# A change to a kernel

A Trainium2 kernel in raw Bass. Each change is traced through the code before it is run; then its result is given, and at the end why.

## The inputs

From the reference program:

~~~python
D_MODEL = 1024
BATCH = 1
SEQ = 256
DEPTH = 2
DEC_BATCH = 8
DEC_SEQ = 1
PAST_LEN = 256
PAGE_SIZE = 128
F32 = jnp.float32
EPS = 1e-6
POOL_WIDTH = D_MODEL // 4
POOL_GROUPS = 4
POOL_GROUP_WIDTH = POOL_WIDTH // POOL_GROUPS
POOL_WINDOWS = (2, 4, 8, 16)
POOL_PREV = max(POOL_WINDOWS) - 1
DIFF_HEADS = 4
DIFF_HEAD_DIM = D_MODEL // 16
DIFF_V_DIM = 2 * DIFF_HEAD_DIM
QK_WIDTH = DIFF_HEADS * 2 * DIFF_HEAD_DIM
ATTN_WIDTH = DIFF_HEADS * DIFF_V_DIM
Q_BLOCK = 128
SSM_WIDTH = D_MODEL // 4
SSM_GROUP_CH = 16
SSM_GROUPS = SSM_WIDTH // SSM_GROUP_CH
SSM_STATE = 64
DT_MIN = 0.001
DT_MAX = 0.1
IN_WIDTH = POOL_WIDTH + 2 * QK_WIDTH + ATTN_WIDTH + SSM_WIDTH
MIX_WIDTH = POOL_WIDTH + ATTN_WIDTH + SSM_WIDTH
NUM_BUCKETS = 32
MAX_EXACT = NUM_BUCKETS // 2
MAX_DISTANCE = 128
N_EXPERTS = 64
TOP_K = 8
N_EXPERT_GROUPS = 8
TOPK_GROUPS = 4
D_EXPERT = D_MODEL // 4
D_SHARED = D_EXPERT
ROUTED_SCALE = 2.5
kernel_name = 'hybrid_pool_diffattn_s5_moe_step'
~~~

The reference program's inputs, by name, type and shape:

~~~text
x_prompt: float32 [1, 256, 1024]
x_sample: float32 [8, 1, 1024]
cache_k: float32 [21, 2, 128, 4, 128]
cache_v: float32 [21, 2, 128, 4, 128]
state_pool: float32 [8, 2, 15, 256]
state_ssm_re: float32 [8, 2, 16, 64]
state_ssm_im: float32 [8, 2, 16, 64]
page_table: int32 [8, 2]
c_prompt: float32 [1, 1024]
c_sample: float32 [8, 1024]
rel_bias: float32 [32, 4]
w_ada: float32 [2, 1024, 6144]
b_ada: float32 [2, 6144]
norm1_g: float32 [2, 1024]
norm2_g: float32 [2, 1024]
final_g: float32 [1024]
w_in: float32 [2, 1024, 2048]
w_out: float32 [2, 1024, 1024]
pool_w: float32 [2, 4, 64, 64]
pool_scale: float32 [2, 256]
lam_q1: float32 [2, 64]
lam_k1: float32 [2, 64]
lam_q2: float32 [2, 64]
lam_k2: float32 [2, 64]
subln_g: float32 [2, 128]
ssm_a_re: float32 [2, 16, 64]
ssm_a_im: float32 [2, 16, 64]
ssm_log_dt: float32 [2, 16]
ssm_b_re: float32 [2, 16, 64, 16]
ssm_b_im: float32 [2, 16, 64, 16]
ssm_c_re: float32 [2, 16, 16, 64]
ssm_c_im: float32 [2, 16, 16, 64]
ssm_d: float32 [2, 256]
glu_w: float32 [2, 256, 256]
glu_b: float32 [2, 256]
router_w: float32 [2, 1024, 64]
router_bias: float32 [2, 64]
exp_w_gate: float32 [2, 64, 1024, 256]
exp_w_up: float32 [2, 64, 1024, 256]
exp_w_down: float32 [2, 64, 256, 1024]
shared_w_gate: float32 [2, 1024, 256]
shared_w_up: float32 [2, 1024, 256]
shared_w_down: float32 [2, 256, 1024]
~~~

## The kernel

This version passes the check below. Parts that the changes do not touch are left out, as marked.

~~~python
import math
import numpy as np
import concourse.bass as bass
from concourse import mybir
F32 = mybir.dt.float32
I32 = mybir.dt.int32
U32 = mybir.dt.uint32
ACT = mybir.ActivationFunctionType
ALU = mybir.AluOpType
AX = mybir.AxisListType
P = 128
D = 1024
KD = D // P
DEPTH = 2
NP_ = 256
NS = 8
T = NP_ + NS
NC = 1 + NS
EPS = 1e-6
POOL_W, HEADS, HD, VD = 256, 4, 64, 128
# ... lines 21 to 28 left out
PAST, PAGE = 256, 128
PAGES = PAST // PAGE
ROWS = NS * HEADS * 2
# ... lines 32 to 36 left out
ADA_SEGS, IN_SEGS, OUT_SEGS = 6 * D // 256, IN_W // 256, D // 256
WIDE_ADA, WIDE_IN = ADA_SEGS // 2, IN_SEGS // 2
ADA_FIRST = 4
ADA_IN = {ADA_FIRST: 5, ADA_FIRST + 1: 8, ADA_FIRST + 2: 11}
ADA_ATTN = ADA_FIRST + len(ADA_IN)
ADA_RING = ADA_ATTN + 1
ADA_LOAD = {ADA_FIRST: 1, ADA_FIRST + 1: 2, ADA_FIRST + 2: 3, ADA_FIRST + 3: 4}
WIDE_OUT = WIDE_IN + WIDE_ADA - ADA_RING
WIDE_SHARED = WIDE_OUT + 1
WIDE_FILLS = WIDE_SHARED + 1
NARROW_OUT = 2 * (ADA_RING - ADA_FIRST)
# ... lines 48 to 83 left out
K_LAM = K_BKT + PAST + 1
# ... lines 85 to 93 left out
def shape_constants():
# ... lines 95 to 106 left out
    row = np.arange(ROWS)
# ... lines 108 to 111 left out
    n = np.arange(PAST + 1)
    large = 16 + (np.log(np.maximum(n, 1).astype(np.float32) / 16) / math.log(8.0) * 16).astype(np.int32)
    bucket = np.where(n < 16, n, np.minimum(large, 31))
    c[bucket, K_BKT + PAST - n] = 1.0
# ... lines 116 to 134 left out
    def __init__(self, sem, per_layer, first=0):
        self.sem, self.per_layer, self.first = sem, per_layer, first
# ... lines 137 to 142 left out
        self.eng, self.sem, self.made = eng, sem, 0
# ... lines 144 to 151 left out
def program(nc, a, out):
# ... lines 153 to 170 left out
    mixT = sb("mixT", [P, KD, T])
# ... lines 172 to 177 left out
    oT = sb("oT", [P, HEADS, T])
    rowsP = sb("rowsP", [P, 4, 512])
    biasT = sb("biasT", [P, HEADS, NP_])
    biasS = sb("biasS", [ROWS, PAST + 1])
    scratch = sb("scratch", [P, 4224])
# ... lines 183 to 207 left out
    decS = sb("decS", [P, PAGES, ROWS])
    prodm = sb("prodm", [P, NS, HEADS, 2])
    qk = sb("qk", [P, NS, HEADS])
    aps = sb("aps", [ROWS, NS])
# ... lines 212 to 225 left out
    ps = keep(nc.psum_tensor("ps", [P, 8, 512], F32))
    skew = nc.dram_tensor("skew", (HEADS * P * BUCKET_COLS,), F32, kind="Internal").ap()
    hrows = nc.dram_tensor("hrows", (T, D), F32, kind="Internal").ap()
    yrows_k = nc.dram_tensor("yrows_k", (T * TOPK, D), F32, kind="Internal").ap()
    sgate = nc.dram_tensor("sgate", (NS, TOPK), F32, kind="Internal").ap()
    ident = cst[:, K_ID:K_ID + P]
    ones = cst[:, K_ONE:K_ONE + P]
    half = cst[:, K_HALF:K_HALF + 2]
    kspare = hT[:, :, :].rearrange("p k t -> p (k t)")[:, 0:2 * PAGES * 512].rearrange("p (j g n) -> p j g n", j=2, g=PAGES)
    kpages = [kbuf[:, 0], kbuf[:, 1], kspare[:, 0], kspare[:, 1]]
    vpages = [vbuf[:, 0], vbuf[:, 1], vbuf[:, 2], vbuf[:, 3], *kpages]
    xrows = projT[:, :, :].rearrange("p a b -> p (a b)")[:, 0:4 * D].rearrange("p (a b) -> p a b", a=4)
    skews = scratch[:, 0:HEADS * BUCKET_COLS].rearrange("p (h i) -> p h i", h=HEADS)
    modrow = scratch[:, 0:1024].rearrange("p (a b) -> p a b", a=2)
    modrow_late = placed("modrow_late", "cosT", 0, [P, 4, 512], F32)
    prod = scratch[:, 0:1024].rearrange("p (g n) -> p g n", g=PAGES)
    sbuf_s = scratch[:, 0:1024].rearrange("p (n m k) -> p n m k", n=2, m=2)
    sbuf_p = scratch[:, 1024:2048].rearrange("p (n m k) -> p n m k", n=2, m=2)
    sbuf_w = scratch[:, 2048:2560].rearrange("p (n k) -> p n k", n=2)
    sbuf_w0 = scratch[:, 2560:2816]
    sbuf_wT = scratch[:, 2816:3840].rearrange("p (n k q) -> p n k q", n=2, k=2)
    vflat = vbuf[:, :, :, :].rearrange("p a g n -> p (a g n)")
    ang = vflat[:, 0:4 * 512].rearrange("p (a j t) -> p a j t", a=4, j=2)
    osq = vflat[:, 0:HEADS * T].rearrange("p (h t) -> p h t", h=HEADS)
    od = vflat[:, 2 * HEADS * T:2 * HEADS * T + 512]
    oroot = vflat[:, HEADS * T:HEADS * T + T]
    rot = scratch[:, 0:3072].rearrange("p (a j t) -> p a j t", a=6, j=2)
    hs = scratch[:, 3072:3072 + 4 * T].rearrange("p (r j t) -> p r j t", r=2, j=2)
    yv = scratch[:, 3072:3072 + 2 * T].rearrange("p (a t) -> p a t", a=2)
    zv = scratch[:, 3072 + 2 * T:3072 + 4 * T].rearrange("p (a t) -> p a t", a=2)
# ... lines 256 to 263 stand in the diff
    span = 2 * (PREV + NP_)
    ue, win_a, win_b = (vflat[:, 2048 + n * span:2048 + (n + 1) * span].rearrange("p (c t) -> p c t", c=2) for n in range(3))
    pooled = mixT[:, 0:2, :]
    act_sh = scratch[:, 0:2 * T].rearrange("p (f t) -> p f t", f=2)
    scT = scratch[0:NE, 2 * T:3 * T]
    PICK = 3 * T
    pick_b = scratch[:, PICK:PICK + 3 * TOPK * BLOCKS].rearrange("p (t k b) -> p t k b", t=3, k=TOPK)
    ROW = PICK + 3 * TOPK * BLOCKS
    pick_a = [scratch[:, ROW:ROW + TOPK * P].rearrange("p (k r) -> p k r", k=TOPK),
              oT[:, :, :].rearrange("p a b -> p (a b)")[:, 0:TOPK * P].rearrange("p (k r) -> p k r", k=TOPK)]
    order = placed("order", "bbT", 0, [P, 3, NE], F32)
    spare_upto = placed("spare_upto", "bbT", 3 * NE, [P, NE], F32)[:, :]
    spare_e = placed("spare_e", "bbT", 4 * NE, [P, SPARE], F32)[:, :]
    kept = scratch[:, ROW + TOPK * NE:ROW + TOPK * NE + 3 * NE].rearrange("p (t e) -> p t e", t=3)
    gate_of = scratch[:, ROW:ROW + TOPK * NE].rearrange("p (k e) -> p k e", k=TOPK)
    spare_is = scratch[:, PICK:PICK + SPARE * NE].rearrange("p (o e) -> p o e", o=SPARE)
    silu, act, actT = (scratch[:, PICK + 256 * n:PICK + 256 * n + 256].rearrange("p (n f) -> p n f", n=2) for n in range(3))
    raw_at = [("vbuf", 0), ("kbuf", 0), ("wide", 0), ("projT", 0), ("wide", 2 * SEG)]
    raw = [placed(f"raw{n}", of, first, [P, 2, SEG], F32) for n, (of, first) in enumerate(raw_at)]
    down_at = [("narrow", 0), ("mixT", 0), ("narrow", SEG), ("hT", 0)]
    dn = [placed(f"dn{n}", of, first, [P, 2, D], F32) for n, (of, first) in enumerate(down_at)]
    xg = [placed(f"xg{n}", "cosT", 512 * n, [P, 512], F32) for n in range(NX)]
    xTs = [placed(f"xTs{n}", "oT", 512 * n, [P, 4, P], F32) for n in range(2)]
    ytok = [placed(f"ytok{n}", "rowsP", 512 * n, [P, 512], F32) for n in range(NY)]
    htok = placed("htok", "projT", 0, [P, 3, D], F32)
    idx_x = placed("idx_x", "decS", 0, [P, BLOCKS], U32)
    idx_y = placed("idx_y", "stS", 0, [P, BLOCKS], U32)
    idx_w = placed("idx_w", "prodm", 0, [P, SPARE], U32)
    gk = placed("gk", "prodm", SPARE, [P, 3, TOPK], F32)
    gsel = placed("gsel", "qk", 0, [NS * TOPK, NS], F32)
    gflat = placed("gflat", "qk", NS, [NS * TOPK, 1], F32)
    shared_p = rowsP[:, :, :].rearrange("p a b -> p (a b)").rearrange("p (c t) -> p c t", c=KD)
    shared_s = i0t[:, 0]
    ysum = [placed("ysum0", "cosT", 0, [P, D], F32), placed("ysum1", "rowsP", D, [P, D], F32)]
    ysam = placed("ysam", "rowsP", 0, [NS * TOPK, D], F32)
    ypart_at = [("narrow", 0), ("narrow", SEG), ("vbuf", 0), ("vbuf", SEG), ("mixT", 0), ("hT", 0), ("kbuf", 0), ("sinT", 0)]
# ... lines 300 to 336 left out
    ada_loaded = [sig(f"ada_loaded{q}", 32) for q in range(ADA_FIRST)]
    x_part = sig("x_part", KD)
    ada_made = sig("ada_made", 12)
    ada_copied = sig("ada_copied", 12)
    ada_turned = sig("ada_turned", 12)
    ada_late = sig("ada_late", WIDE_ADA - ADA_FIRST)
# ... lines 343 to 357 left out
    dec_pv = sig("dec_pv", NS)
    scored = sig("scored", 2 * HEADS)
    biased_ready = sig("biased_ready", 2 * HEADS)
    negmax = sig("negmax", 2 * HEADS)
# ... lines 362 to 364 left out
    w_copied = sig("w_copied", 2 * HEADS)
    pv_made = sig("pv_made", HEADS)
    pv_copied = sig("pv_copied", HEADS)
# ... lines 368 to 382 left out
    gelu_ready, glu_gate = sig("ssm_scalar", 2).parts()
    pool_sample, st_ready, y_ready, ssm_mixed, dec_scored, dec_max, comb_ready, w32_ready, o_ready, o_var, o_root = \
# ... lines 385 to 449 left out
    def modrow_at(q):
        if q < ADA_FIRST:
            return modrow[:, q % 2, :]
        return rowsP[:, 2 + q % 2, :] if q in ADA_IN else modrow_late[:, q % 4, :]
# ... lines 454 to 507 left out
    def _(sp):
# ... lines 509 to 514 left out
        def wait_wide(layer, f):
            if f < 2:
                sp.wait_ge(ada_made.sem, ada_made.by(layer, (2, 4)[f]))
            elif f < WIDE_IN + 2:
# ... lines 519 to 521 left out
        def wide_fill(layer, f):
            ada, win = a["w_ada"][layer], a["w_in"][layer]
            wait_wide(layer, f)
            for j in range(2):
                w, s = (win, ORDER[4 * f + 2 * j] // 2) if f < WIDE_IN else (ada, 2 * (f - WIDE_IN + ADA_RING) + j)
# ... lines 527 to 530 left out
        def narrow_ada(layer, q):
            if q > ADA_FIRST:
                sp.wait_ge(ada_made.sem, ada_made.by(layer, q))
            elif layer == 0:
# ... lines 535 to 547 left out
        for q in range(ADA_FIRST):
            early_ada(0, q)
        for layer in range(DEPTH):
            wout = a["w_out"][layer]
            for f in range(WIDE_OUT):
# ... lines 553 to 556 left out
                for q in range(ADA_FIRST, ADA_RING):
# ... lines 558 to 572 left out
            def gate_up(n):
# ... lines 574 to 576 left out
                elif n == 1:
                    sp.wait_ge(ada_late.sem, ada_late.by(layer, WIDE_ADA - ADA_FIRST))
                    sp.wait_ge(ssm_mixed.sem, ssm_mixed.by(layer, 1))
                elif n == 2:
                    sp.wait_ge(out_first_used.sem, out_first_used.by(layer, 1))
                elif n == 3:
                    sp.wait_ge(hrows_stored.sem, hrows_stored.by(layer, 48))
                elif n == 4:
# ... lines 585 to 590 left out
            def down(n):
# ... lines 592 to 594 left out
                elif n == 1:
                    sp.wait_ge(out_made.sem, out_made.by(layer, KD))
                elif n == 2:
                    sp.wait_ge(sh_down.sem, sh_down.by(layer, KD))
                elif n == 3:
# ... lines 600 to 620 left out
            if layer + 1 < DEPTH:
                for q in range(ADA_FIRST):
# ... lines 623 to 641 left out
    def _(pool):
# ... lines 643 to 648 left out
        gp.memset(skews[:, :, PAST + 1:], NEG)
# ... lines 650 to 666 left out
        for layer in range(DEPTH):
# ... lines 668 to 674 left out
            pool.wait_ge(ada_made.sem, ada_made.by(layer, ADA_FIRST))
# ... lines 676 to 710 left out
            for n, name in enumerate(("k_prompt", "v_prompt")):
                o = out[name].rearrange("b l s h d -> b l s (h d)")
                for t in range(2):
                    store(o[0, layer, P * t:P * t + P, :], rowsP[:, 2 * n + t, :])
# ... lines 715 to 787 left out
    def _(pe):
        mm = nc.tensor.matmul
        def turn(dst, src, n):
            return nc.tensor.transpose(dst, src, ident[0:n, 0:n])
        def times_one(dst, src, n):
            return mm(dst, src, ident[0:n, 0:n], start=True, stop=True)
# ... lines 794 to 802 left out
        for h in range(HEADS):
            mm(ps[:, 4 + h, 0:PAST + 1], relbw[:, h, :], cst[0:32, K_BKT:K_BKT + PAST + 1],
# ... lines 805 to 810 left out
        mm(ps[0:ROWS, 2, 0:PAST + 1], relbs[:, :, :, :].rearrange("p a b c -> p (a b c)"),
           cst[0:32, K_BKT:K_BKT + PAST + 1], start=True, stop=True).then_inc(start_ready, 1)
        def warm(bank, n):
            for _ in range(n):
                mm(ps[:, bank, 0:NP_], ones, cst[:, 0:NP_], start=True, stop=True, skip_group_check=True)
        def sum_square(bank, parts, layer, k, done):
            pe.wait_ge(parts.sem, parts.by(layer, k + 1))
            ins = mm(ps[:, bank, 0:T], ones, hT[:, k, :], start=k == 0, stop=k == KD - 1, skip_group_check=True)
# ... lines 819 to 823 left out
        def ada(layer, q, bank):
            if q < ADA_FIRST:
                pe.wait_ge(ada_loaded[q].sem, ada_loaded[q].by(layer, 32))
                w = early_at(layer, q)
            elif q < ADA_RING:
                for j in range(2):
                    pe.wait_ge(*narrow_at(layer, 2 * (q - ADA_FIRST) + j))
                w = narrow
            else:
                f = q - ADA_RING + WIDE_IN
                pe.wait_ge(*wide_at(layer, f))
                w = wide[:, f % 2]
            seg = w.rearrange("p j (k n) -> p k j n", k=KD)
            for n in range(KD // 4):
                for g in range(4):
                    ins = mm(ps[32 * g:32 * g + 32, bank, :], condT[:, 2 * g + n, :], seg[:, 2 * g + n],
                             start=n == 0, stop=n == KD // 4 - 1, skip_group_check=True, tile_position=(0, 32 * g))
            ins.then_inc(ada_made.sem, 1)
        def ada_turn(layer, q, bank, first):
            pe.wait_ge(ada_copied.sem, ada_copied.by(layer, q + 1))
            rows_ = modrow_at(q)
            for j in range(4):
                ins = mm(ps[:, bank, first + NC * j:first + NC * j + NC], rows_[:, P * j:P * j + P], cst[:, K_SUM:K_SUM + NC],
                         start=True, stop=True)
            ins.then_inc(ada_turned.sem, 1)
        def ada_early(layer):
            for q in range(ADA_FIRST):
                if q >= 2:
                    pe.wait_ge(ada_copied.sem, ada_copied.by(layer, q - 1))
                ada(layer, q, q % 2)
                if q >= 1:
                    ada_turn(layer, q - 1, 2, 4 * NC * (q - 1))
                if (layer, q) == (0, 1):
                    turn_mid(0, 7)
            ada_turn(layer, ADA_FIRST - 1, 2, 4 * NC * (ADA_FIRST - 1))
# ... lines 859 to 875 left out
        for layer in range(DEPTH):
            def W(s, k=1):
                pe.wait_ge(s.sem, s.by(layer, k))
            warm(5, 7 if layer > 0 else 4)
            def drive(p):
                if p >= 1:
                    W(bu_used, p)
                for j in range(2):
# ... lines 884 to 886 left out
                    if j == 0:
                        for r in range(2):
                            ins = mm(ps[:, 6, NS * (2 * r + j):NS * (2 * r + j) + NS], bbT[rows_, r, c // 4, :], u[:, NP_:T],
                                     start=True, stop=True, skip_group_check=True, tile_position=(32 * (c % 4), 0))
                        ins.then_inc(bu_first.sem, 1)
                    for r in range(2):
                        mm(ps[:, 2 + j, NP_ * r:NP_ * r + NP_], bbT[rows_, r, c // 4, :], u[:, 0:NP_],
                           start=True, stop=True, skip_group_check=True, tile_position=(32 * (c % 4), 0))
                W(bu_first, p + 1)
                for r in range(2):
                    ins = mm(ps[:, 6, NS * (2 * r + j):NS * (2 * r + j) + NS], bbT[rows_, r, c // 4, :], u[:, NP_:T],
                             start=True, stop=True, skip_group_check=True, tile_position=(32 * (c % 4), 0))
                ins.then_inc(bu_made.sem, 1)
            def read_out(p):
                W(hs_ready, p + 1)
                for j in range(2):
                    c = 2 * p + j
                    cols = slice(32 * (c % 4), 32 * (c % 4) + 32)
                    for r in range(2):
                        ins = mm(ps[cols, 4 + c // 4, 0:T], cT[:, r, c // 4, cols], hs[:, r, j, :],
# ... lines 907 to 909 left out
            def mix_pool(c):
# ... lines 911 to 916 left out
                mm(ps[:, 7, 0:T], poolw[:, c, :], pooled[:, c, :], start=True, stop=True).then_inc(pool_made.sem, 1)
# ... lines 918 to 925 left out
            for i, c in enumerate(ORDER):
# ... lines 927 to 932 left out
                for k in range(KD):
                    if i == 0:
                        W(h_ready, 1 + k)
                    ins = mm(ps[:, i % 2, 0:T], w[:, k, P * (i % 2):P * (i % 2) + P], hT[:, k, :],
                             start=k == 0, stop=k == KD - 1)
                ins.then_inc(proj_made.sem, 1)
                for q in ADA_IN:
                    if i == ADA_IN[q]:
                        if q > ADA_FIRST:
                            W(ada_late, q - ADA_FIRST)
                        ada(layer, q, 5)
                    elif i == ADA_IN[q] + 1:
                        ada_turn(layer, q, 5, 0)
# ... lines 946 to 957 left out
                elif i == 2:
# ... lines 959 to 961 left out
                elif i == 4:
                    drive(1)
                elif i == 5:
# ... lines 965 to 967 left out
                elif i == 8:
                    drive(2)
                elif i == 9:
                    mix_pool(0)
                elif i == 10:
                    read_out(1)
                    mix_pool(1)
                elif i == 12:
                    drive(3)
                    W(pool_mixed, 2)
                    W(proj_copied, 12)
                    turn_rows(C_K, 0, 7)
                elif i == 13:
                    W(ada_late, len(ADA_IN))
                    read_out(2)
                    W(rows_out, 1)
                    turn_rows(C_K, 1, 7)
            W(proj_copied, PROJ)
            turn_samples(C_Q, HEADS, 0)
            W(rows_out, 2)
            turn_rows(C_V, 0, 7)
            turn_rows(C_V, 1, 1)
            read_out(3)
            W(rows_out, 3)
            turn_samples(C_K, HEADS, 0)
            W(bu_used, SC // 2)
            W(rows_out, 4)
            turn_samples(C_V, HEADS, 7)
            W(rows_out, 5)
            turn_samples(C_POOL, 2, 1)
            W(rows_out, 6)
            for c in range(2):
                ins = turn(ps[0:PREV, 0, P * c:P * c + P], projT[:, c, NP_ - PREV:NP_], P)
            ins.then_inc(rows_made.sem, 1)
            W(st_ready)
# ... lines 1003 to 1011 stand in the diff
                mm(ps[:, 2 + b % 2, :], selb[:, b, :], rowsS[:, 0:512], start=True, stop=True)\
                    .then_inc(q_spread.sem, 1)
                if b == 1:
                    W(gelu_ready)
                    for c in range(2):
# ... lines 1017 to 1029 stand in the diff
            mm(ps[0:ROWS, 6, PAST:PAST + 1], prodm[:, :, :, :].rearrange("p a b c -> p (a b c)"), ones[:, 0:1],
               start=True, stop=True).then_inc(dec_turned.sem, 1)
            def scores(n):
                h, i = n // 2, n % 2
                keys = P * (i + 1)
                if n >= 2:
                    W(biased_ready, n - 1)
                for m in range(2):
                    rows_ = slice(HD * m, HD * m + HD)
                    ins = mm(ps[:, 2 - 2 * i + m, 0:keys], projT[rows_, C_Q + h, P * i:P * i + P],
                             projT[rows_, C_K + h, 0:keys], start=True, stop=True, skip_group_check=True)
# ... lines 1041 to 1057 stand in the diff
                for g in range(PAGES):
                    ins = mm(ps[32 * j:32 * j + 32, 5, :], w32[:, g, b, :], vpages[b][:, g, :], start=b < 4 and g == 0,
                             stop=j > 0 and b >= 4 and g == PAGES - 1, skip_group_check=True, tile_position=(0, 32 * j))
                if b == NS - 1:
                    ins = mm(ps[0:32, 5, :], wself[:, :], rowsS[:, 1024:1536], start=False, stop=True, skip_group_check=True,
                             tile_position=(0, 0))
# ... lines 1064 to 1106 stand in the diff
                         skip_group_check=True, tile_position=(0, 32 * h))
            ins.then_inc(o_sums.sem, 1)
            out_order = [0, 1, 6, 7, 2, 3, 4, 5]
            def out_part(c, ks):
                s = c // 2
                w = (wide[:, WIDE_OUT % 2, 0] if s == 0 else narrow[:, (s - 1) % 2]).rearrange("p (k n) -> p k n", k=KD)
                for k in ks:
                    if c == 0 and k in out_order[4:]:
                        W(attn_mixed, k - 1)
                    ins = mm(ps[:, c % 4, 0:T], w[:, k, P * (c % 2):P * (c % 2) + P], mixT[:, k, :],
                             start=k == out_order[0], stop=k == out_order[-1])
                    if (c, k) == (2, out_order[4]):
                        ins.then_inc(out_first_used.sem, 1)
                return ins
            W(pool_mixed, 2)
            W(ssm_mixed)
            W(biased_ready, 2 * HEADS)
            for c in range(4):
                if c % 2 == 0:
                    pe.wait_ge(*(wide_at(layer, WIDE_OUT) if c == 0 else narrow_at(layer, NARROW_OUT)))
                out_part(c, out_order[:4])
                if c == 1:
                    W(o_root)
                    for h in range(HEADS):
                        mm(ps[:, 4 + h, 0:T], ones[32 * h:32 * h + 1, :], oroot[32 * h:32 * h + 1, :], start=True, stop=True,
                           skip_group_check=True, tile_position=(32 * h, 0)).then_inc(o_spread.sem, 1)
            for c in range(4):
                out_part(c, out_order[4:]).then_inc(out_made.sem, 1)
            for c in range(4, KD):
                if c % 2 == 0:
# ... lines 1137 to 1140 left out
            warm(7, 6)
            for k in range(KD):
                W(h_ready, KD + 1 + k)
                ins = mm(ps[0:NE, 5, 0:T], rw[:, k, :], hT[:, k, :], start=k == 0, stop=k == KD - 1)
# ... lines 1145 to 1162 left out
            for f in range(4):
                w = wide[:, 1, f // 2].rearrange("p (k n) -> p k n", k=KD)
                for k in range(KD):
                    ins = mm(ps[:, f, 0:T], w[:, k, P * (f % 2):P * (f % 2) + P], hT[:, k, :], start=k == 0, stop=k == KD - 1)
                if f in (1, 3):
                    ins.then_inc(sh_made.sem, 1)
                if f == 0:
                    W(chosen_ready)
                    before = cst[:, K_BEFORE:K_BEFORE + P]
                    for t in range(4):
                        dst = ps[:, 6, NE * t:NE * t + NE]
                        for u in range(min(t, 2) + 1):
                            ins = mm(dst, before if u == t else ones, chosen[:, u, :], start=u == 0, stop=u == t, skip_group_check=True)
                        if t == 3:
                            ins = mm(dst, ones[0:NS, :], chosen[0:NS, 2, :], start=False, stop=True, skip_group_check=True)
                    ins.then_inc(places_made.sem, 1)
            for t in range(3):
                n = P if t < 2 else NS
                W(picks_ready, t + 1)
                for k in range(TOPK):
                    ins = mm(ps[:, 6, 256:256 + BLOCKS], pick_a[t % 2][0:n, k, :], pick_b[0:n, t, k, :],
# ... lines 1184 to 1189 left out
            for c in range(KD):
                if c >= 3:
                    W(sh_copied, c - 2)
                for k in range(2):
                    ins = mm(ps[:, (4, 5, 7)[c % 3], 0:T], w[:, k, P * c:P * c + P], act_sh[:, k, :], start=k == 0, stop=k == 1)
# ... lines 1195 to 1202 left out
            def gate_up(n):
# ... lines 1204 to 1206 left out
                for k in range(KD):
                    for h in range(2):
                        ins = mm(ps[64 * h:64 * h + 64, 2 + n % 2, 0:256], xTs[n % 2][:, k % 4, 64 * (k // 4):64 * (k // 4) + 64],
                                 w[:, k, h], start=k == 0, stop=k == KD - 1, skip_group_check=True, tile_position=(0, 64 * h))
                ins.then_inc(gu_made.sem, 1)
            def down(n):
# ... lines 1213 to 1218 left out
                for j in range(2):
                    for h in range(2):
                        ins = mm(ps[64 * h:64 * h + 64, 5 + n % 2, :], actT[:, n % 2, 64 * j:64 * j + 64],
# ... lines 1222 to 1249 left out
            for c in range(KD):
                ins = mm(ps[:, c, NP_:T], ysam[:, P * c:P * c + P], gsel[:, :], start=True, stop=True, skip_group_check=True)
# ... lines 1252 to 1254 left out
            warm(7, 6)
# ... lines 1256 to 1273 left out
    def _(se):
        act_ = nc.scalar.activation
# ... lines 1276 to 1280 left out
        for h in range(HEADS):
            se.wait_ge(start_ready, KD + h + 1)
            act_(skews[:, h, 0:PAST + 1], ps[:, 4 + h, 0:PAST + 1], ACT.Copy).then_inc(start_copied_a, 1)
        quarter = sm[:, 0:1]
        def square(parts, done, layer):
            for k in range(KD):
                se.wait_ge(parts.sem, parts.by(layer, k + 1))
                act_(hT[:, k, :], xT[:, k, :], ACT.Square).then_inc(done.sem, 1)
        def ada_copy(layer, q, bank):
            se.wait_ge(ada_made.sem, ada_made.by(layer, q + 1))
            if q >= ADA_ATTN:
                se.wait_ge(ada_turned.sem, ada_turned.by(layer, q - 3))
            elif q >= 2:
                se.wait_ge(ada_turned.sem, ada_turned.by(layer, q - 1))
            act_(modrow_at(q), ps[:, bank, :], ACT.Copy).then_inc(ada_copied.sem, 1)
# ... lines 1296 to 1334 left out
        for q in range(ADA_FIRST):
            ada_copy(0, q, q % 2)
        sines(0, 0)
        for layer in range(DEPTH):
            def W(s, k=1):
                se.wait_ge(s.sem, s.by(layer, k))
            def ada_columns(q, bank, first):
                W(ada_turned, q + 1)
                act_(modT[:, 4 * q:4 * q + 4, :], ps[:, bank, first:first + 4 * NC].rearrange("p (a b) -> p a b", b=NC),
                     ACT.Copy).then_inc(ada_late.sem, 1)
# ... lines 1345 to 1348 left out
            rows_to = [(rowsP[:, 0, :], ps[:, 7, :]), (rowsP[:, 1, :], ps[:, 7, :]), (rowsS[:, 0:512], ps[0:NS, 0, :]),
                       (rowsP[:, 2, :], ps[:, 7, :]), (rowsP[:, 3, :], ps[:, 1, :]), (rowsS[:, 512:1024], ps[0:NS, 0, :]),
                       (rowsS[:, 1024:1536], ps[0:NS, 7, :]), (rowsS[:, 1536:1792], ps[0:NS, 1, 0:256]),
                       (poolrow[:, :], ps[0:PREV, 0, 0:256])]
            def copy_rows(n):
                W(rows_made, n + 1)
                act_(rows_to[n][0], rows_to[n][1], ACT.Copy).then_inc(rows_out.sem, 1)
            for i, c in enumerate(ORDER):
                W(proj_made, i + 1)
                act_(projT[:, c, :], ps[:, i % 2, 0:T], ACT.Copy).then_inc(proj_copied.sem, 1)
                for q in ADA_IN:
                    if i == ADA_IN[q]:
                        ada_copy(layer, q, 5)
                    elif i == ADA_IN[q] + 1:
                        ada_columns(q, 5, 0)
                if layer > 0 and i == 0:
                    sines(layer, 0)
                if i == 2:
                    sines(layer, 1)
                if i == 1:
                    W(b_turned)
                    act_(bbT[:, :, :, :].rearrange("p a b c -> p (a b c)"), ps[:, 7, :], ACT.Copy).then_inc(cb_copied.sem, 1)
                elif i == 7:
                    sines(layer, 2)
                    if layer == 0:
                        prepare_lam(0)
                elif i in (9, 10):
                    n = i - 9
                    W(pool_made, n + 1)
                    act_(mixT[:, n, :], ps[:, 7, 0:T], ACT.Copy, scale=pT[:, R_PS + n:R_PS + n + 1]).then_inc(pool_mixed.sem, 1)
                elif i == 12:
                    sines(layer, 3)
                    se.wait_ge(cache_stored, layer + 1)
                    copy_rows(0)
                elif i == 13:
                    copy_rows(1)
            for n in range(2, 9):
                copy_rows(n)
            W(st_turned)
            act_(strow[0:2 * SC, 0, :], ps[0:2 * SC, 6, 0:P], ACT.Copy)
            act_(strow[:, 1, :], ps[:, 6, P:2 * P], ACT.Copy).then_inc(st_copied.sem, 1)
            W(y_ready)
            act_(zv, yv, ACT.Gelu_apprx_tanh).then_inc(gelu_ready.sem, 1)
            W(glu_made)
            for c in range(2):
                ins = act_(gv[:, c, :], ps[:, 4 + c, 0:T], ACT.Sigmoid, bias=pT[:, R_GB + c:R_GB + c + 1])
# ... lines 1395 to 1407 stand in the diff
                for m in range(2):
                    ins = act_(sbuf_p[:, n % 2, m, 0:keys], sbuf_s[:, n % 2, m, 0:keys], ACT.Exp,
                               bias=sm[:, 12 + 2 * (n % 2) + m:13 + 2 * (n % 2) + m],
                               accum_out=sm[:, 16 + 2 * (n % 2) + m:17 + 2 * (n % 2) + m])
                ins.then_inc(probs.sem, 1)
            def turned(n):
                h, i = n // 2, n % 2
                W(w_turned, n + 1)
                if h >= 2:
                    W(pv_made, h - 1)
                act_(sbuf_wT[:, h % 2, 0:i + 1, P * i:P * i + P],
                     ps[:, 6, 0:P * (i + 1)].rearrange("p (t q) -> p t q", t=i + 1), ACT.Copy)\
# ... lines 1420 to 1446 stand in the diff
            act_(oroot, oroot, ACT.Sqrt).then_inc(o_sd.sem, 1)
            W(pool_prompt)
            for k in range(KD):
                W(out_added, k + 1)
                act_(hT[:, k, :], xT[:, k, :], ACT.Square).then_inc(squares_2.sem, 1)
            W(ssm_mixed)
            W(var_ready, 2)
            root()
            shift(layer, KD, 24)
            def copy_x(n):
                W(x_turned, n + 1)
                if n == 0:
                    W(table_made, 3)
                elif n >= 2:
                    W(gu_made, n - 1)
                act_(xTs[n % 2][:, :, :].rearrange("p k r -> p (k r)"), ps[:, n % 2, :], ACT.Copy).then_inc(x_copied.sem, 1)
            W(logits)
            act_(scT, ps[0:NE, 5, 0:T], ACT.Sigmoid).then_inc(scores_sig.sem, 1)
            for t in range(3):
                n = P if t < 2 else NS
                for g in range(2):
                    W(htok_made, 2 * t + g + 1)
                    act_(htok[0:n, t, :].rearrange("p (k q) -> p q k", k=KD)[:, 64 * g:64 * g + 64, :],
                         ps[0:n, (4, 7)[g], :].rearrange("p (q k) -> p q k", k=KD), ACT.Copy).then_inc(htok_copied.sem, 1)
            W(sh_made, 1)
            act_(act_sh[:, :, :], ps[:, 0:2, 0:T], ACT.Silu).then_inc(sh_silu.sem, 1)
            se.wait_ge(cache_stored, layer + 2)
            for c in range(KD):
                W(sh_down, c + 1)
                bank = (4, 5, 7)[c % 3]
                act_(shared_p[:, c, :], ps[:, bank, 0:NP_], ACT.Copy, scale=modT[:, 40 + c, 0:1])
                act_(shared_s[:, c, :], ps[:, bank, NP_:T], ACT.Copy).then_inc(sh_copied.sem, 1)
            copy_x(0)
            W(spare_ready)
            for n in range(NSTEP):
# ... lines 1482 to 1489 left out
                elif layer + 1 < DEPTH and n == PREP_STEP + 4:
                    prepare_more(layer + 1)
                    prepare_sin(layer + 1)
                elif layer + 1 < DEPTH and n == PREP_STEP + 9:
                    prepare_lam(layer + 1)
            if layer + 1 < DEPTH:
                for q in range(ADA_FIRST):
                    ada_copy(layer + 1, q, q % 2)
# ... lines 1498 to 1501 left out
        for t in range(3):
            n = P if t < 2 else NS
            se.wait_ge(last["turned"], t + 1)
            for g in range(2):
                act_(yrows[0:n, t, 512 * g:512 * g + 512], ps[0:n, 1 + 2 * t + g, :], ACT.Copy).then_inc(last["copied"], 1)
    @block.vector
    def _(dve):
# ... lines 1509 to 1525 left out
        chain(cp(biasS[:, :], ps[0:ROWS, 2, 0:PAST + 1]))
# ... lines 1527 to 1544 left out
        S = lambda n: sp_[:, n, :]
# ... lines 1546 to 1623 left out
        def modulate(layer):
            dve.wait_ge(ada_turned.sem, ada_turned.by(layer, ADA_FIRST))
# ... lines 1626 to 1655 left out
        for layer in range(DEPTH):
            def W(s, k=1):
                dve.wait_ge(s.sem, s.by(layer, k))
# ... lines 1659 to 1741 left out
            def biased_scores(n):
                h, i = n // 2, n % 2
                keys = P * (i + 1)
                W(scored, n + 1)
                if n >= 2:
                    W(probs, n - 1)
                s = sbuf_s[:, n % 2, :, 0:keys]
                stt(s, ps[:, 2 - 2 * i:4 - 2 * i, 0:keys], HD ** -0.5,
                    biasT[:, h, NP_ - keys:NP_].unsqueeze(1).to_broadcast([P, 2, keys]), ALU.mult, ALU.add)\
                    .then_inc(biased_ready.sem, 1)
                W(biased_ready, n + 1)
                mx = sm[:, 20 + 2 * (n % 2):22 + 2 * (n % 2)]
                chain(v.tensor_reduce(mx, s, AX.X, ALU.max))
                ts(sm[:, 12 + 2 * (n % 2):14 + 2 * (n % 2)], mx, -1.0, None, ALU.mult).then_inc(negmax.sem, 1)
# ... lines 1756 to 1758 left out
                if n >= 2:
                    W(w_turned, n - 1)
                p_ = sbuf_p[:, n % 2]
                rs = sm[:, 24:26]
                chain(v.reciprocal(rs, sm[:, 16 + 2 * (n % 2):18 + 2 * (n % 2)]))
                tt(sm[:, 26:27], rs[:, 1:2], neglam, ALU.mult)
                chain(ts(sbuf_w0[:, 0:keys], p_[:, 0, 0:keys], rs[:, 0:1], None, ALU.mult))
                stt(sbuf_w[:, n % 2, 0:keys], p_[:, 1, 0:keys], sm[:, 26:27], sbuf_w0[:, 0:keys], ALU.mult, ALU.add)\
                    .then_inc(w_ready.sem, 1)
            qs = projT[:, C_Q:C_Q + HEADS, NP_:T].rearrange("p h b -> p b h")
            ks = projT[:, C_K:C_K + HEADS, NP_:T].rearrange("p h b -> p b h")
            chain(tt(qk[:, :, :], qs, ks, ALU.mult))
            for m in range(2):
                ts(prodm[:, :, :, m], qk[:, :, :], half[:, m:m + 1], None, ALU.mult)
            for b in range(NS):
                W(q_spread, b + 1)
                dve.wait_ge(k_loaded[b % 4].sem, k_loaded[b % 4].by(layer, 32 * (b // 4 + 1)))
                for g in range(PAGES):
                    ins = tt(prod[:, g, :], ps[:, 2 + b % 2, :], kpages[b % 4][:, g, :], ALU.mult)
                ins.then_inc(dec_products.sem, 1)
                W(dec_products, b + 1)
                ins = v.tensor_reduce(decS[:, :, 8 * b:8 * b + 8], prod.rearrange("p g (a d) -> p g a d", d=HD), AX.X, ALU.add)
                if b == NS - 1:
                    ins.then_inc(dec_scored.sem, 1)
                else:
                    chain(ins)
                if b == 3:
                    W(glu_gate)
                    tt(mixT[:, 6:8, :], zv, gv, ALU.mult).then_inc(ssm_mixed.sem, 1)
            W(dec_turned)
# ... lines 1789 to 1801 stand in the diff
                for b in range(NS):
# ... lines 1803 to 1812 stand in the diff
                    ins.then_inc(o_ready.sem, 1)
            W(ada_late, 2 + HEADS)
            tt(modT[:, 16:40, :], modT[:, 16:40, :],
               pT[:, R_BADA + 16:R_BADA + 40].unsqueeze(2).to_broadcast([P, 24, NC]), ALU.add).then_inc(mod_ready.sem, 1)
            W(mod_ready, 2)
            scale_of_norm(1, 32, R_N2)
            W(o_sums)
            ts(oroot, ps[:, 4, 0:T], 1.0 / VD, EPS, ALU.mult, ALU.add).then_inc(o_var.sem, 1)
            W(o_sd)
            v.reciprocal(oroot, oroot).then_inc(o_root.sem, 1)
            W(o_ready)
            W(pv_copied, HEADS)
            for h in range(HEADS):
                W(o_spread, h + 1)
                stt(mixT[:, 2 + h, :], ps[:, 4 + h, 0:T], sm[:, 7:8], oT[:, h, :], ALU.mult, ALU.mult)\
                    .then_inc(attn_mixed.sem, 1)
            for c in range(KD):
                W(out_made, c + 1)
                g = modT[:, 16 + c, :]
                tt(sm[:, 32 + 8 * (c % 2):40 + 8 * (c % 2)], ps[:, c % 4, NP_:T], g[:, 1:NC], ALU.mult)
                chain(stt(xT[:, c, 0:NP_], ps[:, c % 4, 0:NP_], g[:, 0:1], xT[:, c, 0:NP_], ALU.mult, ALU.add))
                tt(xT[:, c, NP_:T], xT[:, c, NP_:T], sm[:, 32 + 8 * (c % 2):40 + 8 * (c % 2)], ALU.add).then_inc(out_added.sem, 1)
            W(out_added, KD)
            norm_root(lambda: W(sumsq, 2), 4, var_ready.sem, lambda: W(sd_ready, 2))
            norm_scale(scA[:, 1], modT[:, 24:32, :], h_scaled.sem)
            def activate(n):
                W(silu_ready, n + 1)
                tt(act[:, n % 2, :], silu[:, n % 2, :], ps[:, 2 + n % 2, 128:256], ALU.mult).then_inc(act_ready.sem, 1)
            def copy_y(n):
                W(down_made, n + 1)
# ... lines 1843 to 1848 left out
            W(ada_late, WIDE_ADA - ADA_FIRST)
# ... lines 1850 to 1954 left out
            for n in range(NSTEP):
# ... lines 1956 to 1968 left out
                elif layer + 1 < DEPTH and n == PREP_STEP + 3:
                    prepare_angle(layer + 1)
                elif layer + 1 < DEPTH and n == PREP_STEP + 5:
                    prepare_mid(layer + 1)
                elif layer + 1 < DEPTH and n == PREP_STEP + 7:
                    prepare_bc(layer + 1)
                elif layer + 1 < DEPTH and n == PREP_STEP + 8:
                    prepare_late(layer + 1)
                elif layer + 1 < DEPTH and n == PREP_STEP + 10:
# ... lines 1978 to 2034 left out
~~~

## The check

Each version is built for the chip and then run in the instruction-level simulator with its race detector on. The run must end, and the outputs must be finite and agree with the reference within bounds. A version can fail by a data race, a semaphore race, a deadlock, NaN or inf, wrong values, a read of memory that it has not written, or a refusal by the build. The simulator fills memory that was never written with NaN and refuses most reads of bytes that still belong to an earlier tile.

## Change 1, to the kernel above

~~~diff
--- before.py
+++ after.py
@@ -256,8 +256,8 @@
     gv = yv
     bb = scratch[:, 3072:3328].rearrange("p (r k c) -> p r k c", r=2, k=SC)
     crow2 = scratch[:, 3328:3840].rearrange("p (r t n) -> p r t n", r=2, t=2)
-    comb = scratch[0:ROWS, 1800:1800 + NS * HEADS]
-    pe64 = scratch[0:ROWS, 1536:1536 + PAST + 1]
+    pe64 = mixT[0:ROWS, 2:5, :].rearrange("p k t -> p (k t)")[:, 0:PAST + 1]
+    comb = mixT[0:ROWS, 2:5, :].rearrange("p k t -> p (k t)")[:, 2 * T:2 * T + NS * HEADS]
     selb = oT[0:NS, :, :].rearrange("p a b -> p (a b)")[:, 0:NS * P].rearrange("p (b q) -> p b q", b=NS)
     relbs = placed("relbs", "mixT", HEADS * P, [32, NS, HEADS, 2], F32)
     relbw = mixT[0:32, :, :].rearrange("p a b -> p (a b)")[:, 0:HEADS * P].rearrange("p (h q) -> p h q", h=HEADS)
@@ -1003,9 +1003,8 @@
             turn(ps[0:2 * SC, 6, 0:P], stF[:, :, :].rearrange("p a b -> p (a b)"), P)
             turn(ps[:, 6, P:2 * P], stS[:, :, :, :].rearrange("p a b c -> p (a b c)"), P).then_inc(st_turned.sem, 1)
             for b in range(NS):
-                if b == 5:
+                if b == 6:
                     W(st_copied)
-                if b in (5, 7):
                     warm(6, 2)
                 if b >= 2:
                     W(dec_products, b - 1)
@@ -1017,13 +1016,17 @@
                         for k in range(2):
                             ins = mm(ps[:, 4 + c, 0:T], gluw[:, k, P * c:P * c + P], zv[:, k, :], start=k == 0, stop=k == 1)
                     ins.then_inc(glu_made.sem, 1)
-                elif b == 4:
+                elif b == 2:
                     W(rows_out, 9)
                     ada(layer, ADA_ATTN, 0)
-                elif b == 6:
+                elif b == 3:
                     ada(layer, ADA_ATTN + 1, 1)
-            W(glu_gate)
-            ada(layer, ADA_ATTN + 2, 5)
+                elif b == 4:
+                    W(glu_gate)
+                    ada_turn(layer, ADA_ATTN, 4, 256)
+                elif b == 5:
+                    ada(layer, ADA_ATTN + 2, 5)
+            ada(layer, ADA_ATTN + 3, 7)
             pe.wait_ge(dec_scored.sem, dec_scored.by(layer, 1))
             for g in range(PAGES):
                 times_one(ps[0:ROWS, 6, P * g:P * g + P], decS[:, g, :], P)
@@ -1041,17 +1044,18 @@
                 ins.then_inc(scored.sem, 1)
             W(dec_products, NS)
             scores(0)
-            ada_turn(layer, ADA_ATTN, 4, 256)
-            ada_turn(layer, ADA_ATTN + 1, 0, 0)
-            ada_turn(layer, ADA_ATTN + 2, 1, 0)
-            warm(7, 4)
+            W(ada_copied, ADA_ATTN + 2)
+            scores(1)
+            W(ada_late, len(ADA_IN) + 1)
+            ada_turn(layer, ADA_ATTN + 1, 4, 256)
+            ada_turn(layer, ADA_ATTN + 2, 5, 0)
             W(comb_ready)
+            W(ada_copied, ADA_ATTN + 4)
             for g in range(PAGES):
                 mm(ps[:, 7, 32 * g:32 * g + 32], pe64[:, P * g:P * g + P], comb[:, :], start=True, stop=True)
             mm(ps[0:NS, 7, 64:96], aps[:, :], comb[:, :], start=True, stop=True).then_inc(dec_weights.sem, 1)
+            W(w32_ready)
             W(ada_late, len(ADA_IN) + 3)
-            scores(1)
-            W(w32_ready)
             def decode_values(b):
                 j = b % 4
                 pe.wait_ge(v_loaded[j].sem, v_loaded[j].by(layer, 32 * (b // 4 + 1)))
@@ -1064,43 +1068,43 @@
                 ins.then_inc(dec_pv.sem, 1)
             for b in range(4):
                 decode_values(b)
-            ada(layer, ADA_ATTN + 3, 7)
+            ada(layer, WIDE_ADA - 1, 4)
+            ada_turn(layer, WIDE_ADA - 2, 7, 0)
+            def prompt_values(h):
+                W(w_copied, 2 * h + 2)
+                if h == 0:
+                    W(ada_copied, WIDE_ADA)
+                else:
+                    W(pv_copied, h)
+                mm(ps[:, 4, 0:NP_], rowsP[:, 2, P * h:P * h + P], sbuf_wT[:, h % 2, 0, :],
+                   start=True, stop=False)
+                mm(ps[:, 4, P:NP_], rowsP[:, 3, P * h:P * h + P], sbuf_wT[:, h % 2, 1, P:NP_],
+                   start=False, stop=True).then_inc(pv_made.sem, 1)
             for n in range(2 * HEADS):
                 h, i = n // 2, n % 2
                 if n + 2 < 2 * HEADS:
                     scores(n + 2)
-                if i == 0:
-                    if h >= 1:
-                        W(pv_copied, h)
-                    if ADA_ATTN + 3 + h < WIDE_ADA:
-                        ada_turn(layer, ADA_ATTN + 3 + h, 4, 256)
+                if i == 0 and h >= 1:
+                    prompt_values(h - 1)
+                if n == 2:
+                    W(ada_late, WIDE_ADA - ADA_FIRST - 1)
+                    ada_turn(layer, WIDE_ADA - 1, 7, 256)
                 if n >= 1:
                     W(w_copied, n)
-                    warm(6, 2)
                 W(w_ready, n + 1)
                 for t in range(i + 1):
                     ins = turn(ps[:, 6, P * t:P * t + P], sbuf_w[:, n % 2, P * t:P * t + P], P)
                 ins.then_inc(w_turned.sem, 1)
-                if i == 0:
-                    if ADA_ATTN + 4 + h < WIDE_ADA:
-                        ada(layer, ADA_ATTN + 4 + h, 7)
-                else:
-                    W(w_copied, n + 1)
-                    W(ada_late, min(len(ADA_IN) + 4 + h, WIDE_ADA - ADA_FIRST))
-                    mm(ps[:, 4, 0:NP_], rowsP[:, 2, P * h:P * h + P], sbuf_wT[:, h % 2, 0, :],
-                       start=True, stop=False)
-                    mm(ps[:, 4, P:NP_], rowsP[:, 3, P * h:P * h + P], sbuf_wT[:, h % 2, 1, P:NP_],
-                       start=False, stop=True).then_inc(pv_made.sem, 1)
                 if n == 1:
                     for b in range(4, NS):
                         decode_values(b)
-                elif n == 4:
+                elif n == 5:
                     pe.wait_ge(dec_o_copied.sem, dec_o_copied.by(layer, 1))
                     for k in range(HEADS):
                         ins = mm(ps[:, 5, 32 * k:32 * k + 32], od[:, P * k:P * k + P], cst[:, K_SUM:K_SUM + 32], start=True, stop=True)
                     ins.then_inc(dec_o_turned.sem, 1)
+            prompt_values(HEADS - 1)
             W(pv_copied, HEADS)
-            W(w_copied, 2 * HEADS)
             W(o_squared)
             for h in range(HEADS):
                 ins = mm(ps[32 * h:32 * h + 32, 4, 0:T], ones[:, 0:32], osq[:, h, :], start=True, stop=True,
@@ -1395,13 +1399,14 @@
             ins.then_inc(glu_gate.sem, 1)
             ada_copy(layer, ADA_ATTN, 0)
             ada_copy(layer, ADA_ATTN + 1, 1)
+            ada_columns(ADA_ATTN, 4, 256)
             ada_copy(layer, ADA_ATTN + 2, 5)
-            ada_columns(ADA_ATTN, 4, 256)
+            ada_copy(layer, ADA_ATTN + 3, 7)
             W(dec_max)
             act_(pe64[:, :], pe64[:, :], ACT.Exp, bias=sm[0:ROWS, 9:10], accum_out=sm[0:ROWS, 10:11])\
                 .then_inc(dec_exp.sem, 1)
-            ada_columns(ADA_ATTN + 1, 0, 0)
-            ada_columns(ADA_ATTN + 2, 1, 0)
+            ada_columns(ADA_ATTN + 1, 4, 256)
+            ada_columns(ADA_ATTN + 2, 5, 0)
             def exps(n):
                 keys = P * (n % 2 + 1)
                 W(negmax, n + 1)
@@ -1420,27 +1425,32 @@
                     .then_inc(w_copied.sem, 1)
             exps(0)
             exps(1)
-            ada_copy(layer, ADA_ATTN + 3, 7)
+            ada_copy(layer, WIDE_ADA - 1, 4)
+            ada_columns(WIDE_ADA - 2, 7, 0)
+            def copy_values(h):
+                W(pv_made, h + 1)
+                act_(oT[:, h, 0:NP_], ps[:, 4, 0:NP_], ACT.Copy).then_inc(pv_copied.sem, 1)
+            def square_values(h):
+                W(pv_copied, h + 1)
+                if h == 0:
+                    W(dec_pv, 4)
+                act_(osq[:, h, 0:NP_], oT[:, h, 0:NP_], ACT.Square)
             for n in range(2 * HEADS):
                 h = n // 2
-                if n >= 1 and n + 1 < 2 * HEADS:
-                    exps(n + 1)
-                if n % 2 == 0 and ADA_ATTN + 3 + h < WIDE_ADA:
-                    ada_columns(ADA_ATTN + 3 + h, 4, 256)
+                if n % 2 == 0 and h >= 1:
+                    copy_values(h - 1)
+                if n == 2:
+                    ada_columns(WIDE_ADA - 1, 7, 256)
                 turned(n)
-                if n % 2 == 0:
-                    if ADA_ATTN + 4 + h < WIDE_ADA:
-                        ada_copy(layer, ADA_ATTN + 4 + h, 7)
-                else:
-                    W(pv_made, h + 1)
-                    act_(oT[:, h, 0:NP_], ps[:, 4, 0:NP_], ACT.Copy).then_inc(pv_copied.sem, 1)
-                    W(pv_copied, h + 1)
-                    if n == 1:
-                        W(dec_pv, 4)
-                    act_(osq[:, h, 0:NP_], oT[:, h, 0:NP_], ACT.Square)
-                if n == 2:
+                if n + 2 < 2 * HEADS:
+                    exps(n + 2)
+                if n % 2 == 0 and h >= 1:
+                    square_values(h - 1)
+                if n == 3:
                     W(dec_pv, NS)
                     act_(od, ps[:, 5, :], ACT.Copy).then_inc(dec_o_copied.sem, 1)
+            copy_values(HEADS - 1)
+            square_values(HEADS - 1)
             W(o_ready)
             act_(osq[:, :, NP_:T], oT[:, :, NP_:T], ACT.Square).then_inc(o_squared.sem, 1)
             W(o_var)
@@ -1789,13 +1799,14 @@
             chain(stt(pe64[:, :], ps[0:ROWS, 6, 0:PAST + 1], HD ** -0.5, biasS[:, :], ALU.mult, ALU.add))
             chain(v.reduce_max(sm[0:ROWS, 8:9], pe64[:, :], AX.X))
             ts(sm[0:ROWS, 9:10], sm[0:ROWS, 8:9], -1.0, None, ALU.mult).then_inc(dec_max.sem, 1)
+            biased_scores(0)
             W(dec_exp)
             v.reciprocal(sm[0:ROWS, 11:12], sm[0:ROWS, 10:11])
             chain(stt(sm[0:ROWS, 8:9], cst[0:ROWS, K_M1:K_M1 + 1], sm[0:ROWS, 6:7], cst[0:ROWS, K_M0:K_M0 + 1], ALU.mult, ALU.add))
             ts(aps[:, :], cst[0:ROWS, K_AB:K_AB + NS], pe64[:, PAST:PAST + 1], None, ALU.mult)
             ts(comb[:, :], cst[0:ROWS, K_CMB:K_CMB + 32], sm[0:ROWS, 8:9], sm[0:ROWS, 11:12], ALU.mult, ALU.mult)\
                 .then_inc(comb_ready.sem, 1)
-            biased_scores(0)
+            biased_scores(1)
             W(dec_weights)
             cp(wself[:, :], ps[0:NS, 7, 64:96])
             for g in range(PAGES):
@@ -1803,10 +1814,10 @@
                     ins = cp(w32[:, g, b, 4 * b:4 * b + 4], ps[:, 7, 32 * g + 4 * b:32 * g + 4 * b + 4])
             ins.then_inc(w32_ready.sem, 1)
             for n in range(2 * HEADS):
-                if n + 1 < 2 * HEADS:
-                    biased_scores(n + 1)
                 weights(n)
-                if n == 5:
+                if n + 2 < 2 * HEADS:
+                    biased_scores(n + 2)
+                if n == 6:
                     W(dec_o_turned)
                     for h in range(HEADS):
                         ins = cp(oT[:, h, NP_:T], ps[:, 5, 32 * h:32 * h + 32].rearrange("p (b h) -> p h b", h=HEADS)[:, h, :])
~~~

### Trace

**Step 1. The hunks in order.**
- `pe64` and `comb` move from `scratch` 1536 and 1800 to `mixT[0:64, 2:5]`.
- PE sample loop: ada 7 (bank 0), ada 8 (bank 1), turn 7 (bank 4, column 256) and ada 9 (bank 5) run at b = 2, 3, 4, 5. Ada 10 (bank 7) follows the loop.
- PE middle: `scores(1)` moves ahead of the decode weights. Turns 8 and 9 go to banks 4 and 5, with waits on `ada_copied` 9 and 11 and on `ada_late` 4 and 6.
- PE attention loop: ada 11 goes to bank 4, turn 10 to bank 7 column 0, turn 11 to bank 7 column 256. `prompt_values` lags by one head, and the `dec_o` transposes move to n = 5.
- ScalarE: copies and columns follow those banks. `copy_values` and `square_values` lag, and `exps` runs two ahead.
- DVE: `biased_scores` runs two ahead, and the `oT` sample copy moves to n = 6.

**Step 2. Constants.** `WIDE_ADA` = 12, `ADA_ATTN` = 7, `ADA_RING` = 8, `len(ADA_IN)` = 3. `ada_late` reaches 3 after q = 6, then 4, 5, 6, 7, 8 for q = 7..11. `WIDE_ADA - 2` is 10, the same q as `ADA_ATTN + 3`, so each q from 7 to 11 has one ada, copy, turn and columns, in ascending order on both engines.

**Step 3. New home of pe64 and comb.** Three planes give 792 elements; pe64 takes 0..256 and comb 528..559, so they do not overlap. Planes 2..4 are contiguous, hence the flattening is legal, and the operands start at partition 0 with 64 rows. Do other writers reach planes 2..4 meanwhile? `pooled` is planes 0..1, and `tt(mixT[:, 6:8...` is planes 6..7. `relbs` (flat 512..575) is read only by the start matmuls. `dn1` waits `out_made` 8. The next writer is the DVE `stt(mixT[:, 2 + h...`, which comes after the DVE's own `W(dec_weights)`, so the PE reads are finished. PE reads planes 2..5 only behind `W(attn_mixed, k - 1)`. DVE writes pe64 before the Exp (`dec_max`), and reads it after `dec_exp`. The move also removes the overlap with `sbuf_p` (1024..2047).

**Step 4. Banks in the sample loop.** Ada 7 and 8 follow `W(rows_out, 9)`, which ends the reads of banks 0, 1 and 7. Turn 7 and ada 9 follow `W(glu_gate)`, which ends the sigmoid reads of banks 4 and 5. Ada 10 into bank 7 is covered by the same `rows_out` 9. The one remaining warm into bank 6 is at b = 6, directly behind `W(st_copied)`.
Can b = 4 block? ScalarE needs `glu_made` (PE, b = 1), then ada 7 and 8 (b = 2, 3), and then waits for turn 7. PE waits for `ada_copied` 8 first, which ScalarE gives before that wait. No cycle.

**Step 5. Slots of `modrow_late`.** q = 7..11 use 3, 0, 1, 2, 3. Copy 11 waits `ada_turned` 8, which is turn 7. Slot 3 is therefore free.

**Step 6. The middle section.** `scores(0)` uses banks 2, 3 after `W(dec_products, NS)`. `scores(1)` uses banks 0, 1: `W(ada_copied, 9)` means copies 7 and 8 have read them. Turn 8 in bank 4 follows `ada_late` 4. Turn 9 in bank 5 waits `ada_copied` 10 itself, so the ada 9 data has been read. Bank 7 weights follow `W(ada_copied, 11)`. Decode accumulation into bank 5 and ada 11 into bank 4 follow `ada_late` 6. Turn 10 in bank 7 follows `w32_ready`, after the DVE's copies out of it.
Dependency order: DVE gives `dec_max`, does biased 0 with `scored` 1, then `dec_exp`, `comb_ready`, biased 1 with `scored` 2, then waits `dec_weights`. PE issues `scores(1)` before it waits `comb_ready`, so this closes. ScalarE has made copy 10 before `W(dec_max)`, and PE issued ada 10 before the transposes that `dec_turned` reports. Closed.

**Step 7. Has_written bits in bank 5.** The Trainium skill's PSUM page says a start matmul clears its bank's bits in the quadrants written. Between decode 3 and decode 4 PE runs ada 11 (bank 4), turn 10 (bank 7), scores (banks 0..3) and turns into bank 6. Bank 5 is untouched, so the partial sums survive. `prompt_values(0)` comes at n = 2, in bank 4.

**Step 8. Double buffers with a distance of two.** `exps(n)` opens with `W(negmax, n + 1)` only. Could it overwrite `sbuf_p[n % 2]` before weights(n-2) reads it? DVE runs weights(n) then biased(n+2), so negmax for n comes after weights(n-2). Good. Biased n waits `probs` n-1, which is exps(n-2), guarding `sbuf_s` and `sm` 12..15. Scores(n+2) waits `biased_ready` n+1. For weights, the `w_turned` n-1 wait guards `sbuf_w`. Line 1756..1758 is left out.

**Step 9. Attention loop by hand.** n = 0: scores 2 (needs biased 0), turn 0; ScalarE turned 0, exps 2. n = 1: scores 3, turn 1, decodes 4..7. n = 2: scores 4 needs biased 2, which needs weights 0 and `scored` 3, all available. Prompt 0 waits `w_copied` 2 and `ada_copied` 12, so bank 4 has been read; turn 11 waits `ada_late` 7, so columns 10 are read. ScalarE then does copy_values 0, columns 11, turned 2, in the order PE produces them. Middle trip n = 4: prompt 1 needs `w_copied` 4 and `pv_copied` 1; turned 4 waits `pv_made` 1 before refilling `sbuf_wT[0]`. Last: prompt 3 waits `w_copied` 8, which replaces the removed wait; PE then waits `pv_copied` 4.

**Step 10. dec_o chain.** ScalarE copies `od` at n = 3 after `dec_pv` 8; PE waits it at n = 5; DVE waits at n = 6, after weights 6. PE's n = 5 needs nothing from weights 7. `od` lies over `vpages[2]` and `osq` over pages 0 and 1, both guarded by `dec_pv` (8 and 4). No cycle.

**Step 11. Indirect users of the moved signals.** Raw tile 1 fills `kbuf` behind `ada_late` 8. That must imply decodes 4..7 are done: turn 11 is issued at n = 2, behind the n = 1 decodes, and the TensorE page says matmuls complete in program order. Still implied. DVE's `W(ada_late, 2 + HEADS)` is 6, q = 9, modT 16..39: right. Bank 7 is next written by `o_spread` h = 3, after `o_root`, which follows `o_squared` from ScalarE, later than columns 11 there.

**Step 12. Weight fills.** Ada 10 now runs before the first four decodes and needs wide fill 6 by then. The wait lines of `wait_wide` and the fill loop are partly left out; whether an SP wait on `dec_pv` stands ahead of fill 6 cannot be seen. The natural condition, ada 8 made, holds early.

**Step 13. Weighing.** No printed line gives a fault. The riskiest new access is `exps` two ahead into `sbuf_p`, closed by `weights(n)` preceding `biased_scores(n + 2)`; next is pe64 in `mixT`, closed by `W(dec_weights)`. A hidden SP wait is the remaining risk. The forecast is that the version passes.

Verdict before the run: it passes the check (chance of passing: 83 in 100).

### Result

The version passed the check. It also gave the right result on a Trainium2 chip.

## Why change 1 passed

A near version failed with a data race:

~~~text
RaceCondition: Single-core race (core 0)
WRITE(scratch) without proper synchronization with prior op READ(scratch) which is PE instruction #424, but this WRITE is only synchronized with PE instructions through #423.
Prior Instruction I-4260 :  PE Matmult wait:S[ada_copied]>=11 out=[dt.float32@ps_set+3584:[[4096, 128], [1, 32]]] in=[dt.float32@scratch_set+1800:[[4224, 64], [1, 32]], dt.float32@scratch_set+1536:[[4224, 64], [1, 128]]] start_tensor_calc=True stop_tensor_calc=True tile_size=(64, 128) tile_position=(0, 0) 
[cut]
~~~

From that version to this one:

~~~diff
--- before.py
+++ after.py
@@ -257,6 +257,6 @@
     bb = scratch[:, 3072:3328].rearrange("p (r k c) -> p r k c", r=2, k=SC)
     crow2 = scratch[:, 3328:3840].rearrange("p (r t n) -> p r t n", r=2, t=2)
-    comb = scratch[0:ROWS, 1800:1800 + NS * HEADS]
-    pe64 = scratch[0:ROWS, 1536:1536 + PAST + 1]
+    pe64 = mixT[0:ROWS, 2:5, :].rearrange("p k t -> p (k t)")[:, 0:PAST + 1]
+    comb = mixT[0:ROWS, 2:5, :].rearrange("p k t -> p (k t)")[:, 2 * T:2 * T + NS * HEADS]
     selb = oT[0:NS, :, :].rearrange("p a b -> p (a b)")[:, 0:NS * P].rearrange("p (b q) -> p b q", b=NS)
     relbs = placed("relbs", "mixT", HEADS * P, [32, NS, HEADS, 2], F32)
~~~

The delicate point is the earlier second prompt score. `scores(1)` now stands before `W(comb_ready)`, and the DVE runs `biased_scores(1)` before `W(dec_weights)`. So `negmax` can reach 2, and `exps(1)` can start, while PE still reads `pe64` and `comb` for the decode weights.

`exps(1)` writes `sbuf_p[:, 1]`, which is `scratch` 1536 to 2047. In the near version `pe64` began at 1536 and `comb` at 1800, both inside it. The message names the reader: the matmul on `scratch_set+1800` and `scratch_set+1536`, PE #424. It does not name the writer's instruction. The likely one is `exps(1)`: `exps(0)` stays below 1536, and ScalarE's last PE wait, in `ada_columns(ADA_ATTN + 2, 5, 0)`, covers the turn issued just before those matmuls, which fits "through #423".

In the kernel before the change `scores(1)` was issued after the weight matmuls, so `scored` 2 implied those reads were over.

Here the two `mixT[0:ROWS, 2:5, :]` lines remove the overlap. The next writer there, the `stt(mixT[:, 2 + h, :]` on the DVE, follows its own `W(dec_weights)`. The rule, from the message and the code: a write needs a wait that covers another engine's last read of the same bytes.

The trace in hindsight. The forecast was right. Step 3 decided it: it cleared the new place by `W(dec_weights)` and noted that the move ends the overlap with `sbuf_p`. It did not say that the earlier `scores(1)` makes that separation necessary; step 6 traced the order without drawing that link, and step 13 ranked the `mixT` move only second. Step 12 rested on left-out SP lines about wide fill 6; the completed run settles that no wait there blocks. Step 8 left one omitted DVE stretch open, and the pass shows no fault from it in this run.

To carry over. When a score or softmax step is moved ahead of matmuls that read a shared scratch buffer, compute the column ranges of both and find the wait that put the write after those reads; if the move drops it, the ranges must be disjoint or the write needs a new wait that covers those reads.
